# A change to a kernel

A Trainium2 kernel in Tile. Each change is traced through the code before it is run; then its result is given, and at the end why.

## The inputs

From the reference program:

~~~python
D_MODEL = 2048
BATCH = 1
SEQ = 512
DEPTH = 1
MEM_LEN = 256
NORM_EPS = 1e-6
DA_HEADS = 8
DA_QK_DIM = 64
DA_V_DIM = 2 * DA_QK_DIM
DA_WIDTH = DA_HEADS * DA_V_DIM
Q_BLOCK = 128
HG_HEADS = 8
HG_DK = 128
HG_DV = 128
HG_WIDTH = HG_HEADS * HG_DV
HG_CHUNK = 64
MIX_WIDTH = DA_WIDTH + HG_WIDTH
DA_Q_COLS = DA_HEADS * 2 * DA_QK_DIM
DA_K_COLS = DA_HEADS * 2 * DA_QK_DIM
DA_V_COLS = DA_WIDTH
HG_KEY_COLS = HG_HEADS * HG_DK
HG_VAL_COLS = HG_HEADS * HG_DV
IN_SIZES = (DA_Q_COLS, DA_K_COLS, DA_V_COLS, HG_KEY_COLS, HG_KEY_COLS, HG_VAL_COLS, HG_VAL_COLS)
IN_COLS = sum(IN_SIZES)
IN_SPLITS = tuple(int(v) for v in np.cumsum(IN_SIZES)[:-1])
REL_BUCKETS = 32
REL_MAX_DIST = 128
CX_HEADS = 4
CX_HEAD_DIM = 128
CX_WIDTH = CX_HEADS * CX_HEAD_DIM
FFN_HIDDEN = ((8 * D_MODEL // 3 + 255) // 256) * 256
kernel_name = "hymba_style_diffattn_hgrn2_hybrid"
_drawn_inputs = setup_inputs
def setup_inputs(seed: int = 0) -> dict:
    key = jax.random.key(seed)
    ks = jax.random.split(key, 24)
    def w(k, shape, fan_in):
        return jax.random.normal(k, shape, jnp.float32) * fan_in ** -0.5
    def gain(k, shape):
        return 1.0 + 0.02 * jax.random.normal(k, shape, jnp.float32)
    return {
        "x": jax.random.normal(ks[0], (BATCH, SEQ, D_MODEL), jnp.float32),
        "mem": jax.random.normal(ks[1], (BATCH, MEM_LEN, D_MODEL), jnp.float32),
        "w_in": w(ks[2], (DEPTH, D_MODEL, IN_COLS), D_MODEL),
        "w_out": w(ks[3], (DEPTH, MIX_WIDTH, D_MODEL), MIX_WIDTH),
        "w_cq": w(ks[4], (DEPTH, D_MODEL, CX_WIDTH), D_MODEL),
        "w_ckv": w(ks[5], (DEPTH, D_MODEL, 2 * CX_WIDTH), D_MODEL),
        "w_co": w(ks[6], (DEPTH, CX_WIDTH, D_MODEL), CX_WIDTH),
        "w_ffn_in": w(ks[7], (DEPTH, D_MODEL, 2 * FFN_HIDDEN), D_MODEL),
        "w_ffn_out": w(ks[8], (DEPTH, FFN_HIDDEN, D_MODEL), FFN_HIDDEN),
        "mix_pre_g": gain(ks[9], (DEPTH, D_MODEL)),
        "mix_post_g": gain(ks[10], (DEPTH, D_MODEL)),
        "cross_pre_g": gain(ks[11], (DEPTH, D_MODEL)),
        "cross_post_g": gain(ks[12], (DEPTH, D_MODEL)),
        "mem_norm_g": gain(ks[13], (DEPTH, D_MODEL)),
        "ffn_pre_g": gain(ks[14], (DEPTH, D_MODEL)),
        "ffn_post_g": gain(ks[15], (DEPTH, D_MODEL)),
        "da_subln_g": gain(ks[16], (DEPTH, DA_V_DIM)),
        "hg_onorm_g": gain(ks[17], (DEPTH, HG_DV)),
        "lambda_q1": 0.1 * jax.random.normal(ks[18], (DEPTH, DA_QK_DIM), jnp.float32),
        "lambda_k1": 0.1 * jax.random.normal(ks[19], (DEPTH, DA_QK_DIM), jnp.float32),
        "lambda_q2": 0.1 * jax.random.normal(ks[20], (DEPTH, DA_QK_DIM), jnp.float32),
        "lambda_k2": 0.1 * jax.random.normal(ks[21], (DEPTH, DA_QK_DIM), jnp.float32),
        "hg_lb_logits": 0.5 * jax.random.normal(ks[22], (DEPTH, HG_KEY_COLS), jnp.float32),
        "rel_bias": 0.1 * jax.random.normal(ks[23], (REL_BUCKETS, DA_HEADS), jnp.float32),
    }
def setup_inputs(seed=0):
    import zlib
    import numpy as np
    out = dict(_drawn_inputs(seed))
    spreads = {}
    factors = {'mix_post_g': 3.597,
     'cross_pre_g': 4.543,
     'cross_post_g': 13.967,
     'mem_norm_g': 2.948,
     'ffn_pre_g': 10.896,
     'ffn_post_g': 22.075,
     'da_subln_g': 4.352,
     'hg_onorm_g': 6.153}
    for name, (base, spread) in spreads.items():
        noise = np.random.default_rng([zlib.crc32(name.encode()), seed]).standard_normal(out[name].shape)
        drawn = base * np.exp(spread * noise) if base else spread * noise
        out[name] = __import__('jax').numpy.asarray(drawn.astype(out[name].dtype))
    for name, factor in factors.items():
        out[name] = (out[name] * factor).astype(out[name].dtype)
    return out
~~~

## The kernel

This version passes the check below. Parts that the changes do not touch are left out, as marked.

~~~python
import itertools
import math
from contextlib import ExitStack
import numpy as np
import concourse.bass as bass
import concourse.tile as tile
from concourse import mybir
from concourse.masks import make_identity
F32 = mybir.dt.float32
F32R = mybir.dt.float32r
U8 = mybir.dt.uint8
I8 = mybir.dt.int8
U32 = mybir.dt.uint32
AF = mybir.ActivationFunctionType
ALU = mybir.AluOpType
AX = mybir.AxisListType
PSUM = bass.MemoryType.PSUM
DRAM = bass.MemoryType.DRAM
P = 128
S = 512
D = 2048
NT = S // P
NK = D // P
NH = 8
MEM = 256
CXH = 4
FH = 5632
NHID = FH // P
EPS = 1e-6
LAM_INIT = 0.8 - 0.6 * math.exp(-0.0)
DA_SCALE = 64 ** -0.5
CX_SCALE = 128 ** -0.5
NEG = -1e30
FLOOR = 2.0 ** -60
LN_FLOOR = 60.0 * math.log(2.0)
LEVELS = (64, 32, 16, 8, 4, 2)
HS = LEVELS + (1,)
R_QDA, R_KDA, R_VDA, R_F, R_QHG, R_I, R_G = (1024 * i for i in range(7))
C_HGON, C_DASUB, C_LB, C_LAM = 0, 1, 2, 10
NCOL = 10
G_MIXPRE, G_CXPRE, G_MEM, G_FFNPRE = range(4)
G_MIXPOST, G_CXPOST, G_FFNPOST = range(3)
CHUNK = [tuple(512 * c + P * j for j in range(4)) for c in range(4)]
NCH = FH // 512
OUT_GROUPS = (range(0, 3), range(3, 7), range(7, 11))
def unit_plan():
    plan = []
    def a_form(w, col):
        plan.extend(("A", w, (col,), u) for u in range(2))
    def b_form(w, cols, kts):
        kts = tuple(kts)
        plan.extend(("B", w, tuple(cols), kts[i:i + 2]) for i in range(0, len(kts), 2))
# ... lines 53 to 90 left out
def pack_quads(w):
    out = np.zeros((NCH, 4, 4, P, 2, 512), np.float32)
    for c in range(NCH):
        for b in range(4):
            col = (b % 2) * FH + 512 * c
            blk = w[1024 * (b // 2):1024 * (b // 2 + 1), col:col + 512]
            out[c, b] = blk.reshape(4, 2, P, 512).transpose(0, 2, 1, 3)
    return out.reshape(NCH, 4, 4, P, 1024)
def pack_out(w):
    v = w.reshape(NCH, 2, 2, P, 2, 2, 512)
    return np.ascontiguousarray(v.transpose(0, 4, 1, 5, 3, 2, 6)).reshape(NCH, 2, 4, P, 1024)
# ... lines 102 to 116 left out
def level_masks():
    p = np.arange(P)[:, None]
    out = []
    for H in HS:
        n = np.repeat(np.arange(P // (2 * H)), H)
        m = [(p // (2 * H) == n) & ((p // H) % 2 == d) for d in range(2)]
        out.extend(m)
    return np.concatenate(out, axis=1).astype(np.float32)
class Build:
    LA = 2
    def __init__(self, tc, io, plan):
        self.tc, self.nc, self.io, self.plan = tc, tc.nc, io, plan
        self.pos = 0
        self.loaded = 0
        self.ready = {}
        self.hid = {}
        self.sums = {}
        self.dest = {}
        self.ahead = 60
        self.raw = {}
    def _load(self, i):
        if i < len(self.plan) and i not in self.raw:
            t = self.wraw.tile([P, 1024], F32, tag="raw", name=f"raw{i}")
            for sl in self.parts(i):
                self.nc.sync.dma_start(t[:, sl], self.io["w"][i][:, sl])
            self.raw[i] = t
    @staticmethod
    def parts(i):
        return (slice(0, 512), slice(512, 1024)) if i == 0 else (slice(0, 1024),)
    def _split(self, i):
        if i < len(self.plan) and i not in self.ready:
# ... lines 148 to 153 left out
            else:
                hi = self.wsp.tile([P, 1024], F32R, tag="hi", name=f"hi{i}")
                lo = self.wsp.tile([P, 1024], F32R, tag="lo", name=f"lo{i}")
# ... lines 157 to 165 left out
    def unit(self, want):
        i = self.pos
        assert self.plan[i] == want, (i, self.plan[i], want)
        self.pos += 1
        for j in range(i, i + self.LA + 1):
            self._split(j)
        for j in range(i + self.LA + 1, i + self.LA + 3):
            self._load(j)
        return self.ready.pop(i)
    def mm3(self, out, ah, al, bh, bl, start, stop, on=False):
        mm = self.nc.tensor.matmul
        mm(out, ah, bh, start=start, stop=False, skip_group_check=on)
        mm(out, ah, bl, start=False, stop=False, skip_group_check=on)
        mm(out, al, bh, start=False, stop=stop, skip_group_check=on)
    def a_form(self, w, col, hTh, hTl, n=S, t0=0, tick=None):
        ps = self.psA.tile([P, 512], F32, tag="a", name="psa")
# ... lines 182 to 193 left out
    def b_form(self, w, cols, kts, xT, ntok=NT, tok0=0, tick=None, us=None):
        ps = [self.psA.tile([P, 512], F32, tag="a", name="psb4") for _ in range(ntok)]
# ... lines 196 to 213 left out
    def psb(self, name="psb"):
        return self.psB.tile([P, 512], F32, tag="b", name=name)
    def rsqrt_mean(self, ss, n, cols=1, out=None):
        v = self.small.tile([P, 4], F32, tag="rs", name="rs")
        self.nc.vector.tensor_scalar(v[:, :cols], ss, 1.0 / n, EPS, op0=ALU.mult, op1=ALU.add)
        r = self.small.tile([P, 4], F32, tag="rr", name="rr") if out is None else out
        self.nc.gpsimd.tensor_tensor(r[:, :cols], v[:, :cols], self.mhalf[:, :cols], op=ALU.pow)
        return r
    def to_hT(self, t, rows, gain, hTh, hTl, js, pool):
        nc = self.nc
        for j in js:
            ps = self.psb("pst")
            for k in range(4):
                nc.tensor.transpose(ps[:, k * P:(k + 1) * P], rows[j][:, k * P:(k + 1) * P], self.ident)
            for k in range(4):
                self.gain_split(ps[:, k * P:(k + 1) * P], gain, 4 * j + k, hTh[j][:, k, t * P:(t + 1) * P],
                                hTl[j][:, k, t * P:(t + 1) * P])
    def ht_tiles(self, n=S):
        h = [self.ht.tile([P, 4, 512], F32R, tag=f"h{j}", name=f"hTh{j}") for j in range(4)]
        l = [self.ht.tile([P, 4, 512], F32R, tag=f"l{j}", name=f"hTl{j}") for j in range(4)]
        return h, l
    def gain(self, pool, row):
        g = pool.tile([P, D], F32, tag="g", name=f"gain{row}")
        self.nc.sync.dma_start(g, self.io["gains"][row:row + 1, :].broadcast_to([P, D]))
        return g
    def load_rows(self, pool, src, t, tag="x"):
        out = []
        for c in range(4):
            x = pool.tile([P, 512], F32, tag=tag, name="xr")
            self.nc.sync.dma_start(x, src[t * P:(t + 1) * P, 512 * c:512 * c + 512])
            out.append(x)
        return out
    def long_row(self, pool, src, t):
        x = pool.tile([P, 1, D], F32, tag="long", name="long", bufs=4)
        self.nc.sync.dma_start(x[:, 0, :], src[t * P:(t + 1) * P, :])
        return [x[:, 0, :]]
    def square(self, x, ss, c, pool):
        junk = pool.tile(list(x.shape), F32, tag="junk", name="junk", bufs=1)
        self.nc.scalar.activation(junk, x, AF.Square, accum_out=ss[:, c:c + 1])
    def row_rstd(self, rows, pool, out=None, ss=None):
        nc = self.nc
        if ss is None:
            ss = self.small.tile([P, 4], F32, tag="ss", name="ss")
            for c, row in enumerate(rows):
                self.square(row, ss, c, pool)
            ss = ss[:, :len(rows)]
        st = self.small.tile([P, 1], F32, tag="st", name="st")
        nc.vector.reduce_sum(st, ss, axis=AX.X)
        return self.rsqrt_mean(st, D, out=out)[:, 0:1]
    def gain_split(self, x, gain, kt, dh, dl):
        g = self.gcols[:, gain * NK + kt:gain * NK + kt + 1]
        self.nc.scalar.mul(dh, x, g)
        self.nc.vector.scalar_tensor_tensor(dl, x, g, dh.bitcast(F32), op0=ALU.mult, op1=ALU.subtract)
    def owed(self, t, rows, rn, pool):
        nc = self.nc
        r = self.row_rstd(rows, pool, rn[0][:, t:t + 1])
        yield
        dg = self.diagp.tile([P, P], F32, tag="diag", name="diag")
        nc.vector.tensor_scalar(dg, self.ident, r, None, op0=ALU.mult)
        ps = self.psb("psn")
        nc.tensor.matmul(ps[:, :P], self.ones, dg, start=True, stop=True)
        nc.scalar.copy(rn[1][:, t * P:(t + 1) * P], ps[:, :P])
        yield
    def pre_norm(self, t, rows, gain, hT, rn, pool):
        self.to_hT(t, rows, gain, *hT, range(2), pool)
        yield
        self.to_hT(t, rows, gain, *hT, range(2, 4), pool)
        yield
        yield from self.owed(t, rows, rn, pool)
    def gained(self, t, c, row, g, pool):
        if t not in self.sums:
            self.sums[t] = self.small.tile([P, 4], F32, tag="sums", name="sums")
        self.square(row, self.sums[t], c, pool)
        self.nc.vector.tensor_mul(row, row, g[:, 512 * c:512 * c + 512])
    def gained_from(self, t, c, row, ps, g, pool):
        if t not in self.sums:
            self.sums[t] = self.small.tile([P, 4], F32, tag="sums", name="sums")
        with self.tc.high_priority(self.ahead):
            self.square(ps, self.sums[t], c, pool)
            self.nc.vector.tensor_mul(row, ps, g[:, 512 * c:512 * c + 512])
    def post_norm(self, t, rows, res, pool, dst):
        nc = self.nc
        xr = self.load_rows(pool, res, t) if pool is not None else res
        r = self.row_rstd(None, None, ss=self.sums.pop(t))
        yield
        for c in range(4):
            nc.vector.scalar_tensor_tensor(rows[c], rows[c], r, xr[c], op0=ALU.mult, op1=ALU.add)
            nc.sync.dma_start(dst[t * P:(t + 1) * P, 512 * c:512 * c + 512], rows[c])
    def chains(self, ts, rows, gpre, res, dst, hT, pool):
        def one(t):
            yield from self.post_norm(t, rows[t], res, pool, dst)
            yield
            yield from self.pre_norm(t, rows[t], gpre, hT, self.rn, pool)
        return self.in_turn(*(one(t) for t in ts))
    @staticmethod
    def ticker(gen, n=1, every=1):
        calls = itertools.count()
        def tick():
            if next(calls) % every == 0:
                for _ in range(n):
                    next(gen, None)
        return tick
    def constants(self, const, c1, scr):
        nc, io = self.nc, self.io
        cols = const.tile([P, NCOL], F32, name="cols")
        nc.sync.dma_start(cols, io["cols"])
        self.g_on = cols[:, C_HGON:C_HGON + 1]
        self.g_da = const.tile([P, 1], F32, name="g_da")
        nc.vector.tensor_scalar(self.g_da, cols[:, C_DASUB:C_DASUB + 1], 1.0 - LAM_INIT, None, op0=ALU.mult)
        lg = cols[:, C_LB:C_LB + NH]
        mx = scr.tile([P, NH], F32, name="lbmx")
        nc.vector.tensor_copy(mx, lg)
        ex = scr.tile([P, NH], F32, name="lbex")
        nc.vector.tensor_sub(ex, lg, mx)
        nc.scalar.activation(ex, ex, AF.Exp)
        rc = scr.tile([P, NH], F32, name="lbrc")
        nc.vector.reciprocal(rc, ex)
        p0 = scr.tile([P, NH], F32, name="lbp")
        nc.vector.tensor_mul(p0, ex, rc)
        self.lb = const.tile([P, NH], F32, name="lb")
        nc.vector.tensor_sub(self.lb, p0, p0)
        self.lb1 = const.tile([P, NH], F32, name="lb1")
        nc.vector.tensor_scalar(self.lb1, self.lb, -1.0, 1.0, op0=ALU.mult, op1=ALU.add)
        lam = scr.tile([P, 4, 64], F32, name="lamv")
        nc.sync.dma_start(lam, io["lams"].unsqueeze(0).broadcast_to([P, 4, 64]))
        lp = scr.tile([P, 2, 64], F32, name="lamp")
        nc.vector.tensor_mul(lp, lam[:, 0:4:2, :], lam[:, 1:4:2, :])
        ls = scr.tile([P, 2], F32, name="lams")
        nc.vector.reduce_sum(ls, lp, axis=AX.X)
        nc.scalar.activation(ls, ls, AF.Exp)
        self.nlam = const.tile([P, 1], F32, name="nlam")
        nc.vector.tensor_sub(self.nlam, ls[:, 1:2], ls[:, 0:1])
        nc.vector.tensor_scalar(self.nlam, self.nlam, 1.0, -LAM_INIT, op0=ALU.mult, op1=ALU.add)
        masks = c1.tile([P, P * len(HS)], U8, name="masks")
        for i in range(2):
            n = min(512, masks.shape[-1] - 512 * i)
            mf = self.acc.tile([P, 512], F32, tag="acc", name="mf")
# ... lines 351 to 353 left out
    def bias_rows(self, scr, dram):
        nc, io = self.nc, self.io
        rb = scr.tile([33, NH], F32, name="rb")
        nc.vector.memset(rb[32:33, :], 1.0)
        nc.sync.dma_start(rb[0:32, :], io["rel_bias"])
        oh = self.acc.tile([P, 512], F32, tag="acc", name="oh")[:33, :384]
# ... lines 360 to 362 left out
        rt = self.acc.tile([P, 512], F32, tag="acc", name="rt")[:NH, :384]
        nc.vector.tensor_copy(rt, ps[:NH, :384])
        self.rdram = dram.tile([NH, P, 384], F32, name="rdram")
        one = dram.tile([NH, 384], F32, name="rone")
        nc.scalar.dma_start(one, rt)
        nc.scalar.dma_start(self.rdram.rearrange("h p u -> p h u"), one.unsqueeze(0).broadcast_to([P, NH, 384]))
    def start(self, const, c1, scr, xs, dram):
        nc, io = self.nc, self.io
        self.gcols = const.tile([P, 4 * NK], F32, name="gcols")
        nc.sync.dma_start(self.gcols, io["gcols"])
        nc.scalar.preload_act_table_set("natural_log_exp_and_others")
        self.ident = const.tile([P, P], F32, name="ident")
        make_identity(nc, self.ident)
        self.mhalf = const.tile([P, 4], F32, name="mhalf")
        nc.gpsimd.memset(self.mhalf, -0.5)
        self.ones = const.tile([P, P], F32, name="ones")
        nc.gpsimd.memset(self.ones, 1.0)
        self.rn = const.tile([P, NT], F32, name="rcol"), const.tile([P, S], F32, name="rrow")
        self.nr = const.tile([P, NT], F32, name="nrcol")
        hTh, hTl = self.hT = self.ht_tiles()
        xT = []
        def load(u, part=slice(0, 2)):
            if u < NK // 2:
                if u == len(xT):
                    xT.append(xs.tile([P, 2, S], F32, tag="xT", name="xT", bufs=4))
                nc.sync.dma_start(xT[u][:, part, :], io["xT"][u][:, part, :])
# ... lines 389 to 394 left out
        ps = [self.psA.tile([P, 512], F32, tag="a", name="psv") for _ in range(NT)]
# ... lines 396 to 414 left out
        for t in range(NT):
            for _ in norms[t]:
                pass
            v = self.vip.tile([P, 512], F32, tag="vi", name="vi")
# ... lines 419 to 421 left out
    def projections(self, h, hTh, hTl, tick):
        nc, at, R = self.nc, self.at, self.rn[1]
        if h % 2 == 0 and h:
# ... lines 425 to 429 left out
            for t in range(NT):
                v = self.vip.tile([P, 512], F32, tag="vi", name="vi")
# ... lines 432 to 435 left out
        z = at.tile([P, 2, S], F32, tag="z", name="z")
# ... lines 437 to 441 left out
        HALF = (slice(0, 64), slice(64, 128))
        qs = at.tile([P, 2, S], F32R, tag="qda", name="qda")
        ps = self.a_form("w_in", R_QDA + h * P, hTh, hTl, tick=tick)
        y = self.acc.tile([P, S], F32, tag="acc", name="qy")
# ... lines 446 to 449 left out
        ks = at.tile([P, 2, S], F32R, tag="kda", name="kda")
        kl = at.tile([P, 2, S], F32R, tag="kdl", name="kdl")
        ps = self.a_form("w_in", R_KDA + h * P, hTh, hTl, tick=tick)
        y = self.acc.tile([P, S], F32, tag="acc", name="ky")
# ... lines 454 to 460 left out
        qh = at.tile([P, S], F32, tag="qhg", name="qhg", bufs=2)
# ... lines 462 to 465 left out
    def store_cat(self, h, which, make):
        nc = self.nc
        if h < NH - 1:
            c = self.acc.tile([P, 512], F32, tag="acc", name=f"cat{h}{which}")
            make(c)
            self.cat[(h, which)] = c
        else:
            c = self.at.tile([P, 512], F32, tag="M", name=f"cat{h}{which}")
            make(c)
            dh, dl = self.cat_dst(h, which)
            nc.scalar.copy(dh, c)
            nc.vector.tensor_sub(dl, c, dh.bitcast(F32))
    @staticmethod
    def in_turn(*gens):
        gens = list(gens)
        while gens:
            for g in list(gens):
                if next(g, "end") == "end":
                    gens.remove(g)
            yield
    def diff_attention(self, h, r):
        nc, at, small, vv = self.nc, self.at, self.small, r["v"]
        T = at.tile([P, 256], F32, tag="T", name="T")
# ... lines 489 to 492 left out
        oda = at.tile([P, NT, P], F32, tag="o", name="oda")
        sm = small.tile([P, 2, NT], F32, tag="sm", name="sm")
        ssd = small.tile([P, NT], F32, tag="ssd", name="ssd")
        for qt in range(NT):
# ... lines 497 to 499 left out
            for m in range(2):
# ... lines 501 to 504 left out
                nm = small.tile([P, 1], F32, tag="nm", name="nm")
                nc.vector.reduce_max(nm, ps[:, :w], axis=AX.X, negate=True)
                p = at.tile([P, 512], F32, tag="p", name="p", bufs=3)
# ... lines 508 to 513 left out
            cf = small.tile([P, 1], F32, tag="cf", name="cf")
# ... lines 515 to 521 left out
            aT = at.tile([P, 512], F32, tag="aT", name="aT")
# ... lines 523 to 530 left out
        r0 = small.tile([P, NT], F32, tag="r0", name="r0")
# ... lines 532 to 546 left out
    def recurrence(self, h, r):
        nc, at, small = self.nc, self.at, self.small
        z, qh, ii = r["z"], r["qh"], r["i"]
        A = at.tile([P, 2, S], F32, tag="A", name="A")
# ... lines 551 to 559 left out
        kk = at.tile([P, S], F32, tag="kk", name="kk")
        nc.vector.tensor_scalar(kk, f, -1.0, 1.0, op0=ALU.mult, op1=ALU.add)
        yield
        b = at.tile([P, S], F32, tag="b", name="b")
        lf = at.tile([P, S], F32, tag="M", name="lf")
        nc.vector.tensor_scalar(lf, f, FLOOR, None, op0=ALU.max)
        nc.scalar.activation(lf, lf, AF.Ln)
        zm = at.tile([P, S], F32, tag="M", name="zm")
# ... lines 568 to 573 left out
        AT = at.tile([P, NT, P], F32, tag="AT", name="AT")
        nc.gpsimd.memset(AT, 0.0)
        qk = at.tile([P, S], F32, tag="M", name="qk")
        nc.gpsimd.tensor_mul(qk, qh, kk)
        def tl(x, H):
            return x.rearrange("p (n two h) -> p n two h", two=2, h=H)
        def view(x, o, *dims):
            return bass.AP(x.tensor, x.offset + o, [list(x.ap[0])] + [list(d) for d in dims])
        def halves(M, H, first):
            return view(M, P if first else H, (2 * H, S // (2 * H)), (1, H))
        def add_level(H, M):
            ps = self.psb("psl")
            for t in range(0, NT, 2):
                nc.tensor.matmul(ps[:, 64 * t:64 * t + P], M[:, (t + 1) * P:(t + 2) * P],
                                 view(M, t * P + H, (2 * P - H, 2), (2 * H, 64 // H), (1, H)), start=True, stop=True)
            for t in range(0, NT, 2):
                shape = lambda x: x.rearrange("p (d n h) -> p d n h", d=2, h=H)
                nc.vector.copy_predicated(view(AT, t * P + H, (P - H, 2), (2 * H, 64 // H), (1, H)),
                                          shape(self.masks[H]), shape(ps[:, 64 * t:64 * t + P]))
        yield
        for H in LEVELS:
            M = at.tile([P, S + P], F32, tag="M", name="M")
# ... lines 596 to 605 left out
            if H == LEVELS[0]:
                M1 = at.tile([P, S + P], F32, tag="M", name="M1")
# ... lines 608 to 613 left out
                dg = small.tile([P, NT], F32, tag="dg", name="dg")
# ... lines 615 to 617 left out
        kd = at.tile([P, S], F32, tag="M", name="kd")
# ... lines 619 to 625 left out
        kdT = at.tile([P, S], F32, tag="M", name="kdT")
        nc.scalar.copy(kdT[:, :3 * P], pst[:, :3 * P])
        eb = at.tile([P, S], F32, tag="qe", name="eb")
# ... lines 629 to 634 left out
        St = at.tile([P, 3, P], F32, tag="S", name="St")
# ... lines 636 to 648 left out
        og = at.tile([P, NT, P], F32, tag="og", name="og")
        ssg = small.tile([P, NT], F32, tag="ssd", name="ssg")
# ... lines 651 to 669 left out
    def run(self):
        with ExitStack() as st:
            tc = self.tc
            pool = lambda name, bufs=1, **k: st.enter_context(tc.tile_pool(name=name, bufs=bufs, **k))
# ... lines 674 to 680 left out
            self.acc = self.right.enter_context(tc.tile_pool(name="acc", bufs=16, side="right"))
            self.wraw = self.right.enter_context(tc.tile_pool(name="wraw", bufs=3, side="right"))
# ... lines 683 to 685 left out
            self.x1d = dram.tile([S, D], F32, name="x1d")
            self.x2d = dram.tile([S, D], F32, name="x2d")
            self.od = dram.tile([8, 2, NCH, P, 512], F32, name="od")
            with tc.tile_pool(name="c1", bufs=1) as c1, tc.tile_pool(name="vi", bufs=8) as self.vip:
                with tc.tile_pool(name="scr", bufs=1) as scr, tc.tile_pool(name="xs", bufs=2) as xs:
                    self.start(const, c1, scr, xs, dram)
                with tc.tile_pool(name="at", bufs=1) as at:
# ... lines 693 to 711 left out
        def ct(i, t):
            while todo and 2 * todo[0][0] + todo[0][1] < i + 5:
                h, w = todo.pop(0)
                dh, dl = self.cat_dst(h, w)
                c = self.cat.pop((h, w))
                with self.tc.high_priority(self.ahead):
                    nc.scalar.copy(dh, c)
                    nc.vector.tensor_sub(dl, c, dh.bitcast(F32))
            return cth[i // 4][:, i % 4, t * P:(t + 1) * P], ctl[i // 4][:, i % 4, t * P:(t + 1) * P]
# ... lines 721 to 724 left out
        for _ in bg:
            pass
    def out_pass(self, chunks, n, tick, g=None, pool=None):
        nc = self.nc
        for c in chunks:
            ps = self.b_form("w_out", CHUNK[c], self.pairs[:n], self.ct, tick=tick)
            for t in range(NT):
                a = self.acc.tile([P, 512], F32, tag="acc", name="mixed")
                if g is None:
                    nc.scalar.copy(a, ps[t])
                else:
                    self.gained_from(t, c, a, ps[t], g, pool)
                self.rows[t][c] = a
    def mem_norm(self, hT, rn, pool):
        for k in range(0, NK, 2):
            x = pool.tile([P, 2, MEM], F32, tag="x", name="memT")
            self.nc.sync.dma_start(x, self.io["memT"][k // 2])
            for a in range(2):
                h, l = (v[(k + a) // 4][:, (k + a) % 4, :] for v in hT)
                self.gain_split(x[:, a, :], G_MEM, k + a, h, l)
            yield
        for t in range(MEM // P):
            yield from self.owed(t, self.load_rows(pool, self.io["mem"], t), rn, pool)
    def cross(self):
        nc, tc, io = self.nc, self.tc, self.io
        with ExitStack() as st, self.right as rt:
            pool = lambda name, bufs=1: st.enter_context(tc.tile_pool(name=name, bufs=bufs))
            side = lambda name, bufs: rt.enter_context(tc.tile_pool(name=name, bufs=bufs, side="right"))
            af1 = pool("af1")
            cst = st.enter_context(ExitStack())
            cx = cst.enter_context(tc.tile_pool(name="cx", bufs=1))
            kT = [cx.tile([P, MEM], F32, name=f"ckT{h}") for h in range(CXH)]
            vm = [cx.tile([P, 512], F32, name=f"cv{m}") for m in range(2)]
            rm = cx.tile([P, 2], F32, name="rmcol"), cx.tile([P, MEM], F32, name="rmrow")
            gp = side("gp", 1)
            xp = side("xp", 5)
            with tc.tile_pool(name="mp", bufs=1) as mp:
                mh = [mp.tile([P, 4, MEM], F32R, name=f"mh{j}") for j in range(4)]
                ml = [mp.tile([P, 4, MEM], F32R, name=f"ml{j}") for j in range(4)]
# ... lines 764 to 773 left out
                for half in range(2):
                    for c in range(2):
# ... lines 776 to 779 left out
                        for i in range(2):
                            r = self.rows[2 * half + i][c]
                            with tc.high_priority(300):
                                nc.vector.tensor_add(r, r, ps[i])
                            self.gained(2 * half + i, c, r, gpost, xp)
# ... lines 785 to 797 left out
            ca = cst.enter_context(tc.tile_pool(name="ca", bufs=1))
            oTh = [ca.tile([P, S], F32R, name=f"coh{h}") for h in range(CXH)]
            oTl = [ca.tile([P, S], F32R, name=f"col{h}") for h in range(CXH)]
            def attend(h, qx):
                pT = ca.tile([P, 2, S], F32, tag="pT", name="pT")
                pp = []
                for u in range(2):
# ... lines 805 to 808 left out
                    nm = self.small.tile([P, 2], F32, tag="cnm", name="nm")
                    nc.vector.reduce_max(nm, ps, axis=AX.X, negate=True)
                    p = ca.tile([P, 2, MEM], F32, tag="cp", name="cp", bufs=2)
                    sm = self.small.tile([P, 2], F32, tag="csm", name="csm")
# ... lines 813 to 815 left out
                    rc = self.small.tile([P, 2], F32, tag="crc", name="crc")
                    nc.vector.reciprocal(rc, sm)
                    for i in range(2):
                        nc.vector.tensor_scalar(p[:, i, :], p[:, i, :], rc[:, i:i + 1], None, op0=ALU.mult)
                    pp.append(p)
                yield
# ... lines 822 to 836 left out
            for h in range(CXH):
# ... lines 838 to 840 left out
                qx = ca.tile([P, S], F32, tag="qx", name="qx", bufs=2)
                nc.vector.scalar_tensor_tensor(qx, ps, CX_SCALE, self.rn[1], op0=ALU.mult, op1=ALU.mult)
                bg = attend(h, qx)
            gpost = self.gain(gp, G_CXPOST)
            ox = lambda i, t: (oTh[i][:, t * P:(t + 1) * P], oTl[i][:, t * P:(t + 1) * P])
            rows = [[self.acc.tile([P, 512], F32, tag="acc", name="co") for _ in range(4)] for _ in range(NT)]
            keep = [self.ht.tile([P, 2, 1024], F32R, tag=tag, name="wco") for tag in ("h2", "l2", "h3", "l3")]
# ... lines 848 to 851 left out
            ps = [[self.psA.tile([P, 512], F32, tag="a", name="pswo") for _ in range(2)] for _ in range(2)]
            def co(c, kt, hi, lo):
                for t in range(2):
                    self.mm3(ps[c][t], *ox(kt, t), hi, lo, kt == 0, kt == CXH - 1)
                    tick()
# ... lines 857 to 877 left out
            a11, a12 = (af1.tile([P, 8, 256], F32, name=n) for n in ("a11", "a12"))
            def first_half():
                yield from self.in_turn(*(self.operand_rows(t, rows[t], (a11, a12), xp) for t in range(2)))
                yield from self.operand(1, a11, self.ht, ("h0", "l0"))
                yield from self.operand(2, a12, self.ht, ("h1", "l1"))
            bg = first_half()
            for c in (2, 3, 0, 1):
# ... lines 885 to 891 left out
            af2 = st.enter_context(tc.tile_pool(name="af2", bufs=1, reuse_waits="tile"))
            a21, a22, x1 = (af2.tile([P, 8, 256], F32, name=n) for n in ("a21", "a22", "x1"))
            flat = lambda x: x.rearrange("p k t -> p (k t)")
            def second_half():
                yield from self.in_turn(*(self.operand_rows(t, rows[t], (a21, a22), xp) for t in (2, 3)))
                nc.vector.tensor_sub(flat(x1), flat(a22), flat(a21))
                yield from self.operand(5, x1, self.ht, ("h2", "l2"))
                nc.vector.scalar_tensor_tensor(flat(x1), flat(a11), -1.0, flat(x1), op0=ALU.mult, op1=ALU.subtract)
                yield from self.operand(6, x1, self.ht, ("h3", "l3"))
            bg = second_half()
            tick = self.ticker(bg)
            self.bank = {}
            self.early = []
            for c in range(2):
                cols = tuple(range(512 * c, 512 * c + 512, P))
                for p, k0 in ((1, 0), (2, NK // 2)):
                    self.banks(p)
                    for g in range(4):
                        hi, lo = self.unit(("B", "w_ffn_in", cols, (k0 + 2 * g, k0 + 2 * g + 1)))
                        self.product(p, g, hi, lo, tick)
                self.early.append(dict(self.bank))
            for _ in bg:
                pass
            rt.close()
            self.aside = ExitStack()
            self.a2 = self.aside.enter_context(tc.tile_pool(name="a2", bufs=1, side="right", reuse_waits="tile"))
            nc.vector.scalar_tensor_tensor(flat(a12), flat(x1), -1.0, flat(a12), op0=ALU.mult, op1=ALU.subtract)
            nc.vector.tensor_sub(flat(a21), flat(a11), flat(a21))
            for p, x in ((3, a12), (7, a21), (4, a22)):
                for _ in self.operand(p, x, self.a2, (f"h{p}", f"l{p}")):
                    pass
    def operand_rows(self, t, rows, halves, pool):
# ... lines 924 to 927 left out
        for j in range(4):
# ... lines 929 to 931 left out
            for k in range(4):
# ... lines 933 to 935 left out
                if k % 2:
                    nc.vector.tensor_scalar(dst, ps[:, k * P:(k + 1) * P], g, None, op0=ALU.mult)
                else:
                    nc.scalar.mul(dst, ps[:, k * P:(k + 1) * P], g)
            yield
        r = self.row_rstd(rows, pool, self.rn[0][:, t:t + 1])
        nc.vector.tensor_scalar(self.nr[:, t:t + 1], r, -1.0, None, op0=ALU.mult)
        yield
    def operand(self, p, x, pool, tags):
        hi, lo = (pool.tile([P, 8, 256], F32R, tag=tag, name=f"a{p}{tag[0]}") for tag in tags)
        self.A[p] = hi, lo
        for sl in (slice(0, 4), slice(4, 8)):
            self.nc.scalar.copy(hi[:, sl, :], x[:, sl, :])
            self.nc.vector.tensor_sub(lo[:, sl, :], x[:, sl, :], hi[:, sl, :].bitcast(F32))
            yield
    CHAIN = {1: "y", 6: "y", 7: "y", 4: "y", 5: "z", 3: "z", 2: "w"}
    def banks(self, p, last=False):
        which = self.CHAIN[p]
        if last and p == 4:
            self.bank["v"] = [self.psb("psv") for _ in range(2)]
        elif p in (1, 5, 2):
            if which == "y":
                self.bank[which] = [self.psA.tile([P, 512], F32, tag="a", name="psy") for _ in range(2)]
            else:
                self.bank[which] = [self.psb(f"ps{which}") for _ in range(2)]
        return self.bank[which]
    def product(self, p, g, hi, lo, tick=None, n=4, tiles=(0, 1), alone=False):
        bank = self.bank["v" if alone else self.CHAIN[p]]
        ah, al = self.A[p]
        order = [(a, i) for a in range(2) for i in tiles]
        if g == n - 1:
            order = [(a, i) for i in tiles for a in range(2)]
        for a, i in order:
            j = 2 * g + a
            sl = slice(512 * a, 512 * a + 512)
            self.mm3(bank[i], ah[:, j, i * P:(i + 1) * P], al[:, j, i * P:(i + 1) * P], hi[:, sl], lo[:, sl],
                     j == 0 and (alone or p in (1, 5, 2)), j == 2 * n - 1, not alone and p in (6, 7, 4, 3))
            if tick:
                tick()
    SLOT = {1: "0", 2: "1", 5: "2", 6: "3"}
    @staticmethod
    def sequence(n, early, last):
        run = lambda p: [(p, g) for g in range(n)]
        both = [(6, 0)]
        for g in range(1, n):
            both += [(6, g), (3, g - 1)]
        both.append((3, n - 1))
        if early:
            return run(5) + both + run(7) + run(4)
        return run(1) + (run(2) + run(5) + both + run(7) if last else run(5) + both + run(7) + run(2)) + run(4)
    def ffn(self):
        nc, tc, io = self.nc, self.tc, self.io
        NEED = {1: 0, 5: 1, 6: 3, 2: 2}
        rounds = [("in", c, 0, 4) for c in range(NCH)]
        rounds += [("out", gr, cp, len(OUT_GROUPS[gr])) for gr in range(len(OUT_GROUPS)) for cp in range(2)]
        with ExitStack() as st:
            pool = lambda name, bufs=1: st.enter_context(tc.tile_pool(name=name, bufs=bufs, reuse_waits="tile"))
            stage = pool("stage", 16)
            rawp = pool("rawq", 12)
            steps, loads = [], []
            for r, (kind, c, cp, n) in enumerate(rounds):
                for p, g in self.sequence(n, r < 2, r == len(rounds) - 1):
                    need = [NEED[p]] if p in NEED else []
                    if r < 2:
                        need = {5: [0, 1], 4: [2]}.get(p, need)
                    elif r == len(rounds) - 1 and p == 4:
                        need = [2]
                    for b in need:
                        loads.append(io["wq"][c, b, g] if kind == "in" else io["wo"][OUT_GROUPS[c][g], cp, b])
                    steps.append((r, p, g, len(loads)))
            tiles, kept, got, done = [], {}, [0], [0]
            ready, later = [], []
            end = len(rounds) - 1
            def buf():
                return stage.tile([P, 512], F32, tag="st", name="st")
            def load_to(n):
                while len(tiles) < min(n, len(loads)):
                    x = rawp.tile([P, 1024], F32, tag="r", name="q")
                    nc.sync.dma_start(x, loads[len(tiles)])
                    tiles.append(x)
            def take():
                load_to(got[0] + 1)
                x, tiles[got[0]] = tiles[got[0]], None
                got[0] += 1
                return x
            def split(x):
                hi = self.wsp.tile([P, 1024], F32R, tag="hi", name="qh")
                lo = self.wsp.tile([P, 1024], F32R, tag="lo", name="ql")
                nc.scalar.copy(hi, x)
                nc.vector.tensor_sub(lo, x, hi.bitcast(F32))
                ready.append((hi, lo))
            def prep(n):
# ... lines 1028 to 1032 left out
                with tc.high_priority(self.ahead):
                    if p == 1 or (p == 5 and r < 2):
                        kept[0, g] = take()
                    if p == 1:
# ... lines 1037 to 1051 left out
                    elif p == 2:
                        y = take()
                        split(y)
                        if r < end:
                            add(kept[0, g], y)
                    else:
                        x = kept.pop((0, g))
                        if r < 2 or r == end:
                            add(x, take())
                        split(x)
            def step(n):
# ... lines 1063 to 1069 left out
                if r == end and p == 4:
                    last.append(ready.pop(0))
                    if g == units - 1:
                        for i in range(2):
                            for k, w in enumerate(last):
                                self.product(p, k, *w, n=units, tiles=(i,), alone=True)
                else:
                    self.product(p, g, *ready.pop(0), n=units)
            tmp, last = {}, []
            def keep(name, which):
                tmp[name] = [buf() for _ in range(2)]
                for i in range(2):
                    nc.scalar.copy(tmp[name][i], self.bank[which][i])
            def begin(c):
                self.bank = self.early[c]
                with tc.high_priority(self.ahead):
                    keep(f"s1{c}", "y")
                    add_to(f"s1{c}", "w")
            def add_to(name, which):
                for i in range(2):
                    nc.vector.tensor_add(tmp[name][i], tmp[name][i], self.bank[which][i])
            def finish(half, gate, up):
                pst = [self.psb("psh") for _ in range(2)]
                for i in range(2):
                    t = 2 * half + i
                    s = buf() if half else gate[i]
                    nc.scalar.activation(s, gate[i], AF.Silu, scale=self.rn[0][:, t:t + 1])
                    nc.vector.scalar_tensor_tensor(up[i], up[i], self.nr[:, t:t + 1], s, op0=ALU.mult, op1=ALU.mult)
                    for q in range(4):
                        nc.tensor.transpose(pst[q // 2][:, 256 * (q % 2) + P * i:256 * (q % 2) + P * (i + 1)],
# ... lines 1100 to 1106 left out
            def put(p, c, x):
                hi = stage.tile([P, 512], F32R, tag="st", name="oh")
                lo = stage.tile([P, 512], F32R, tag="st", name="ol")
                nc.scalar.copy(hi, x)
                nc.vector.tensor_sub(lo, x, hi.bitcast(F32))
                nc.scalar.dma_start(self.od[p, 0, c], hi.bitcast(F32))
                nc.scalar.dma_start(self.od[p, 1, c], lo.bitcast(F32))
            def operands(c, half):
                if half == 0:
# ... lines 1116 to 1118 left out
                    return
                (a11, a12), (a21, a22) = tmp["a1"], tmp["a2"]
                x = buf()
                nc.vector.tensor_sub(x, a22, a21)
                put(5, c, x)
                yield
                put(4, c, a22)
                yield
                nc.vector.scalar_tensor_tensor(x, a11, -1.0, x, op0=ALU.mult, op1=ALU.subtract)
                put(6, c, x)
                yield
                nc.vector.scalar_tensor_tensor(a12, x, -1.0, a12, op0=ALU.mult, op1=ALU.subtract)
                put(3, c, a12)
                yield
                nc.vector.tensor_sub(a21, a11, a21)
                put(7, c, a21)
            def after_in(r, c, p):
                if p == 1:
# ... lines 1137 to 1151 left out
                elif p == 7:
                    add_to("p5", "y")
                else:
                    tmp["a2"] = finish(1, self.bank["y"], tmp["p5"])
                    later.append(operands(c, 1))
            acc = [[None] * 4 for _ in range(NT)]
            WHERE = {1: (0, 0, "y"), 5: (1, 1, "z"), 6: (0, 1, "y"), 3: (0, 1, "z"), 7: (1, 1, "y"), 2: (0, 0, "w"),
                     4: (1, 0, "y")}
            def after_out(cp, p, last=False):
                if last and p == 7:
                    for i in range(2):
                        with tc.high_priority(self.ahead):
                            nc.vector.tensor_add(acc[2 + i][2], acc[2 + i][2], self.bank["y"][i])
                half, n, which = WHERE[p]
                if last and p == 4:
                    which = "v"
                for i in range(2):
                    t, col = 2 * half + i, 2 * cp + n
                    if acc[t][col] is None:
                        acc[t][col] = buf()
                        nc.scalar.copy(acc[t][col], self.bank[which][i])
                    else:
                        with tc.high_priority(self.ahead):
                            nc.vector.tensor_add(acc[t][col], acc[t][col], self.bank[which][i])
            def fetch(gr, p):
                tags = [k + self.SLOT[p] for k in "hl"] if p in self.SLOT else [f"{k}{p}" for k in "hl"]
                where = self.ht if p in self.SLOT else self.a2
                ch = OUT_GROUPS[gr]
                self.A[p] = tuple(where.tile([P, 8, 256], F32R, tag=tag, name=f"o{p}{tag[0]}") for tag in tags)
                for k in range(2):
                    for u in range(0, len(ch), 2):
                        n = min(2, len(ch) - u)
                        x = rawp.tile([P, 1024], F32, tag="r", name="or")
# ... lines 1185 to 1188 left out
            SIGN = (1, -1, 1, -1)
            def totals():
                for t in range(NT):
                    for col in range(2):
                        total(t, col)
                        yield
            def total(t, col):
                if t not in self.sums:
                    self.sums[t] = self.small.tile([P, 4], F32, tag="sums", name="sums")
                nc.scalar.activation(tmp["junk"][:, :512], acc[t][col], AF.Square,
                                     accum_out=self.sums[t][:, col:col + 1])
                nc.vector.tensor_mul(acc[t][col], acc[t][col], tmp["gain"][:, 512 * col:512 * col + 512])
            def close(t):
                rr = self.row_rstd(None, None, ss=self.sums.pop(t))
                neg = self.small.tile([P, 1], F32, tag="neg", name="neg")
                nc.vector.tensor_scalar(neg, rr, -1.0, None, op0=ALU.mult)
                for col in range(4):
                    x = acc[t][col]
                    nc.vector.scalar_tensor_tensor(x, x, rr if SIGN[col] > 0 else neg[:, 0:1],
                                                   tmp["x2", t][:, 512 * col:512 * col + 512],
                                                   op0=ALU.mult, op1=ALU.add)
                    nc.sync.dma_start(io["out"][t * P:(t + 1) * P, 512 * col:512 * col + 512], x)
            def residual(t, tag):
                tmp["x2", t] = self.ht.tile([P, D], F32, tag=tag, name="x2r")
                nc.sync.dma_start(tmp["x2", t], self.x2d[t * P:(t + 1) * P, :])
            def after_last(p):
                if p == 1:
                    tmp["gain"] = self.ht.tile([P, D], F32, tag="h0", name="gainf")
                    nc.sync.dma_start(tmp["gain"], io["gains"][G_FFNPOST:G_FFNPOST + 1, :].broadcast_to([P, D]))
                    tmp["junk"] = self.ht.tile([P, D], F32, tag="l0", name="junkf")
# ... lines 1219 to 1239 left out
            begin(1)
            begin(0)
            for n, (r, p, g, _) in enumerate(steps):
                if n and r == 1 and steps[n - 1][0] == 0:
                    self.bank = self.early[1]
                step(n)
                kind, c, cp, units = rounds[r]
# ... lines 1247 to 1249 left out
                if g == units - 1:
                    if kind == "in":
                        after_in(r, c, p)
                        if c == NCH - 1:
                            fetch(0, p)
                    else:
                        after_out(cp, p, r == end)
                        if r == end:
# ... lines 1258 to 1262 left out
    def b_form_in(self, psp, w, cols, kts, xT):
        keep, self.psA = self.psA, _Retag(psp, "b")
        try:
            return self.b_form(w, cols, kts, xT)
        finally:
            self.psA = keep
class _Retag:
    def __init__(self, pool, tag):
        self.pool, self.tag = pool, tag
    def tile(self, shape, dt, tag=None, name=None):
        return self.pool.tile(shape, dt, tag=self.tag, name=name)
class tc_at:
    BUFS = {"M": 3}
    def __init__(self, pool):
        self.pool = pool
    def tile(self, shape, dt, tag, name, bufs=None):
        return self.pool.tile(shape, dt, tag=tag, name=name, bufs=bufs or self.BUFS.get(tag, 1))
_W = ("w_in", "w_out", "w_cq", "w_ckv", "w_co", "w_ffn_in")
_GPRE = ("mix_pre_g", "cross_pre_g", "mem_norm_g", "ffn_pre_g")
_GPOST = ("mix_post_g", "cross_post_g", "ffn_post_g")
_L = ("lambda_q1", "lambda_k1", "lambda_q2", "lambda_k2")
def kernel(**inputs):
# ... lines 1285 to 1306 left out
    io = {k: nc.dram_tensor(f"in_{k}", v.shape, mybir.dt.from_np(v.dtype), kind="ExternalInput").ap()
          for k, v in arrays.items()}
    io["out"] = nc.dram_tensor("out_0", (S, D), F32, kind="ExternalOutput").ap()
    with tile.TileContext(nc) as tc:
        Build(tc, io, plan).run()
    r = run_bass_kernel_spmd(nc, [{f"in_{k}": v for k, v in arrays.items()}], core_ids=[0])
    return r.results[0]["out_0"].reshape(1, S, D)
~~~

## The check

Each version is built for the chip and then run in the instruction-level simulator with its race detector on. The run must end, and the outputs must be finite and agree with the reference within bounds. A version can fail by a data race, a semaphore race, a deadlock, NaN or inf, wrong values, a read of memory that it has not written, or a refusal by the build. The simulator fills memory that was never written with NaN and refuses most reads of bytes that still belong to an earlier tile. Tile gives a tile its slot at its first write; tiles of one tag take their slots in the order in which the code first writes them, while other ready work may be reordered; a deadlock over slots is found when the kernel is built. The race detector takes semaphore waits and drains, with what follows from them, as order. Queue order serves between TensorE's matmuls and transposes, except in the row-tile case below; on another engine it does not order a compute instruction's write after an earlier compute instruction's read, whatever the distance. It also counts as data races, when nothing orders them, two engines on one PSUM bank and 32-partition quadrant, reads included; two matmuls from different row tiles of one tiling mode into one bank and quadrant; and two Pool instructions in which different Q7 cores both read or both write the same 16 partitions, the cores being counted from each operand's start partition. A wait on an engine's compute instruction covers its earlier compute instructions. Most reads of SBUF or PSUM bytes last written under another tensor's name are refused, padding included.

## Change 1, to the kernel above

~~~diff
--- before.py
+++ after.py
@@ -898,6 +898,10 @@
                 yield from self.operand(5, x1, self.ht, ("h2", "l2"))
                 nc.vector.scalar_tensor_tensor(flat(x1), flat(a11), -1.0, flat(x1), op0=ALU.mult, op1=ALU.subtract)
                 yield from self.operand(6, x1, self.ht, ("h3", "l3"))
+                nc.vector.scalar_tensor_tensor(flat(a12), flat(x1), -1.0, flat(a12), op0=ALU.mult, op1=ALU.subtract)
+                yield
+                nc.vector.tensor_sub(flat(a21), flat(a11), flat(a21))
+                yield
             bg = second_half()
             tick = self.ticker(bg)
             self.bank = {}
@@ -915,8 +919,6 @@
             rt.close()
             self.aside = ExitStack()
             self.a2 = self.aside.enter_context(tc.tile_pool(name="a2", bufs=1, side="right", reuse_waits="tile"))
-            nc.vector.scalar_tensor_tensor(flat(a12), flat(x1), -1.0, flat(a12), op0=ALU.mult, op1=ALU.subtract)
-            nc.vector.tensor_sub(flat(a21), flat(a11), flat(a21))
             for p, x in ((3, a12), (7, a21), (4, a22)):
                 for _ in self.operand(p, x, self.a2, (f"h{p}", f"l{p}")):
                     pass
@@ -991,7 +993,11 @@
         with ExitStack() as st:
             pool = lambda name, bufs=1: st.enter_context(tc.tile_pool(name=name, bufs=bufs, reuse_waits="tile"))
             stage = pool("stage", 16)
-            rawp = pool("rawq", 12)
+            few, many = pool("rawl", 2), pool("rawq", 10)
+            slots = [0]
+            def raw(name):
+                slots[0] += 1
+                return (many if (slots[0] - 1) % 12 < 10 else few).tile([P, 1024], F32, tag="r", name=name)
             steps, loads = [], []
             for r, (kind, c, cp, n) in enumerate(rounds):
                 for p, g in self.sequence(n, r < 2, r == len(rounds) - 1):
@@ -1010,7 +1016,7 @@
                 return stage.tile([P, 512], F32, tag="st", name="st")
             def load_to(n):
                 while len(tiles) < min(n, len(loads)):
-                    x = rawp.tile([P, 1024], F32, tag="r", name="q")
+                    x = raw("q")
                     nc.sync.dma_start(x, loads[len(tiles)])
                     tiles.append(x)
             def take():
@@ -1030,7 +1036,7 @@
                 r, p, g, upto = steps[n]
                 load_to(upto + 4)
                 add = lambda x, y: nc.vector.tensor_add(x, x, y)
-                with tc.high_priority(self.ahead):
+                with tc.high_priority(250 if n < 4 else self.ahead):
                     if p == 1 or (p == 5 and r < 2):
                         kept[0, g] = take()
                     if p == 1:
@@ -1082,7 +1088,7 @@
                     nc.scalar.copy(tmp[name][i], self.bank[which][i])
             def begin(c):
                 self.bank = self.early[c]
-                with tc.high_priority(self.ahead):
+                with tc.high_priority(250 if c == 0 else 0):
                     keep(f"s1{c}", "y")
                     add_to(f"s1{c}", "w")
             def add_to(name, which):
@@ -1181,7 +1187,7 @@
                 for k in range(2):
                     for u in range(0, len(ch), 2):
                         n = min(2, len(ch) - u)
-                        x = rawp.tile([P, 1024], F32, tag="r", name="or")
+                        x = raw("or")
                         nc.sync.dma_start(x[:, :512 * n].rearrange("p (c n) -> p c n", n=512),
                                           self.od[p, k, ch[u]:ch[u] + n].rearrange("c p n -> p c n"))
                         nc.scalar.copy(self.A[p][k][:, 2 * u:2 * (u + n), :].rearrange("p a t -> p (a t)"),
@@ -1237,8 +1243,9 @@
                     for t in range(2, 4):
                         total(t, 2)
                         close(t)
+            begin(0)
             begin(1)
-            begin(0)
+            self.bank = self.early[0]
             for n, (r, p, g, _) in enumerate(steps):
                 if n and r == 1 and steps[n - 1][0] == 0:
                     self.bank = self.early[1]
~~~

### Trace

1. Diff, in order.
   - `second_half`: two VectorE operations (writes `a12` from `x1`, and `a21` from `a11`) move into the generator, with a `yield` after each.
   - After `rt.close()`: the same two operations are removed.
   - `ffn`: pool `rawq` of 12 slots becomes `rawl` (2) plus `rawq` (10), both tag "r". `raw(name)` picks the pool by a counter mod 12.
   - `load_to` and `fetch`: use `raw`.
   - `prep`: priority 250 for `n < 4`.
   - `begin`: priority 250 for c 0, otherwise 0.
   - Start: `begin(0)`, `begin(1)`, then `self.bank = self.early[0]`.

2. Moved algebra. Does `x1` hold the same value at its new read? It becomes `a22 - a21`, is read by operand 5, becomes `-a11 - x1`, and is read by operand 6. Then comes `a12 = -x1 - a12`. Nothing writes `x1` between that point and the old position. `a21 = a11 - a21` follows the only earlier read of `a21`, which fed `x1`. The values are unchanged.

3. Could `a12` be overwritten before `operand(2, a12, ...)` has read it? The drain of `first_half` is in lines partly left out. Product 2 reads `self.A[2]` in the same loop that ticks `second_half`, and the accesses are traced on the tile, so the write waits for earlier reads. `for _ in bg: pass` drains the generator before operands 3, 7 and 4 read `a12`, `a21` and `a22`. These are fp32 SBUF operands on VectorE, all at partition 0. Closed by that drain.

4. Space: 12 slots of 4096 bytes before, and 2 + 10 slots of 4096 bytes after. There is no growth.

5. `begin` order. Stage buffers for `s10` are now written before those for `s11`: 2 + 2 of 16. Formerly the last call left `self.bank` at `early[0]`; now the explicit assignment does so, and `steps` still switches to `early[1]` at round 1. `keep` copies "y" and `add_to` adds "w", both from the bank dictionary set inside `begin`. ScalarE and VectorE accesses to these banks are ordered through the PSUM tiles. Priorities change order among ready work only. Closed by `self.bank = self.early[0]`.

6. Load indices, counted from 0, which is also the counter value minus one.
   - Round 0: p 5 needs [0, 1], giving 0..7 with b0 at 0, 2, 4, 6 and b1 at 1, 3, 5, 7. p 6 gives b3 at 8..11. p 4 gives b2 at 12..15.
   - Round 1: 16..31 by the same pattern.
   - Round 2 (`early` false, not last): order 1, 5, 6/3, 7, 2, 4. b0 is 32..35, b1 36..39, b3 40..43, b2 44..47.
   
   The small pool receives indices with index mod 12 in {10, 11}: 10, 11, 22, 23, 34, 35, 46, 47.

7. First trips of the small pool. Tiles 10 and 11 are b3 of groups 2 and 3 in round 0. Tiles 22 and 23 are b0 and b1 of group 3 in round 1, so they wait for round 0's b3 to be finished with. That needs nothing from round 1. Tiles 34 and 35 wait for tiles 22 and 23, which end by round 1's p 4 at the latest: `x = kept.pop((0, g))`, `add(x, take())`, `split(x)`. Round 1's p 4 takes 28..31 from the large pool (28 mod 12 = 4). The needed data is available, so no cycle here.

8. Middle trip, round 2. Tiles 34 and 35 come through `if p == 1 ...: kept[0, g] = take()` for g 2 and 3. They stay in `kept` until p 4 pops them. Large pool at p 6: b0 32, 33, b1 36..39 and b3 40..43 make at most 10, which fits. Does p 2 fit?
   - Group 0 takes 44 and group 1 takes 45, both large pool. If p 7 is the last use of b1 and b3, slots are free.
   - Group 2 takes 46, small pool. Its two slots hold 34 and 35, which are `kept[0, 2]` and `kept[0, 3]`.

9. Who releases 34 or 35? For p 2, the printed lines are `y = take()`, `split(y)`, `if r < end: add(kept[0, g], y)`. For p 4: `x = kept.pop((0, g))`, then `split(x)`. With r = 2, `r < end` holds.
   - The last reader of 34 is `split(x)` at p 4, g 2. It reads what `add(kept[0, 2], y)` wrote, and y is tile 46.
   - The last reader of 35 is `split(x)` at p 4, g 3, after `add(kept[0, 3], y)` with y tile 47.
   - Tile 46's DMA is its first write and needs a slot of `rawl`, so it needs 34 or 35 released. Tile 47 is written after 46 in the same tag.
   
   So 46 waits on 34 or 35; 34 waits on 46; 35 waits on 47, which comes after 46. This is a cycle.

10. Does the single pool of 12 have the same cycle? There tile 46 can take any released slot. After p 7 the b1 and b3 tiles 36..43 can be gone, leaving eight slots besides 32..35. The split removes that freedom: slots freed in `rawq` cannot serve `rawl`. If slots instead followed a strict rotation, 44 would already wait on 32 in the old code with the same dependency. So the old code's passing fits either a free choice of slot or a rebinding of `kept[0, g]` in the left-out lines of `prep`.

11. That rebinding is the doubt. Lines 1037 to 1051 could move the running sum into b1's or b3's tile and let b0 go after p 7; then 46 would find a slot. No printed line does so. The printed lines make `kept[0, g]` the b0 tile and accumulate into it by `add(x, y)` in place. The Trainium skill's Tile page has slots allocated from a free pool, but does not say which free slot a tile takes.

12. `fetch` uses `raw("or")`. Each such tile is written by a DMA and read at once by `nc.scalar.copy`; it holds nothing long. Round 2's cycle would come earlier. Part of `fetch` is left out.

13. Weighing. The moved algebra, the order of `begin` and the space all close. The two-slot pool, given b0 groups 2 and 3 of round 2 and then asked for b2 groups 2 and 3 while both are still held, produces a wait that the printed lines do not resolve. The priorities do not alter it, since it is a data dependency. A cycle over slots would be found when the kernel is built. The forecast is a deadlock, with the left-out part of `prep` as the main reservation.

Verdict before the run: it deadlocks (chance of passing: 36 in 100).

### Result

The version deadlocked.

~~~text
DeadlockException: Deadlock detected!
Tile q_11065 (needed by I-11066, InstDMACopy from kernel.py::1020) is waiting for a slot of tag 'r' of pool 'rawl' (bufs=2); all of that tag's slots are held by q_10757, q_10776.
Tile q_11508 (needed by I-11509, InstDMACopy from kernel.py::1020) is waiting for a slot of tag 'r' of pool 'rawq' (bufs=10); all of that tag's slots are held by q_10717, q_10736, q_11224, q_11243, q_11264, q_11285, q_11400, q_11418, q_11456, q_11484.
If the tiles on a line above must be live at the same time, raise bufs= for their tag or give some of them another tag.
  line 1317, in kernel: with tile.TileContext(nc) as tc:
~~~

## Trying a fix

Step 9 found it. `q_11065` is likely load 46; `q_10757` and `q_10776`, holding `rawl`, are likely kept loads 34 and 35. `q_11508` stalls behind. No `kept[0, g]` tile may sit in `rawl`; quarters 2 and 3 of groups 2 and 3 can.

~~~diff
--- before.py
+++ after.py
@@ -995,8 +995,6 @@
             stage = pool("stage", 16)
             few, many = pool("rawl", 2), pool("rawq", 10)
-            slots = [0]
-            def raw(name):
-                slots[0] += 1
-                return (many if (slots[0] - 1) % 12 < 10 else few).tile([P, 1024], F32, tag="r", name=name)
+            def raw(name, small=False):
+                return (few if small else many).tile([P, 1024], F32, tag="r", name=name)
             steps, loads = [], []
             for r, (kind, c, cp, n) in enumerate(rounds):
@@ -1008,5 +1006,6 @@
                         need = [2]
                     for b in need:
-                        loads.append(io["wq"][c, b, g] if kind == "in" else io["wo"][OUT_GROUPS[c][g], cp, b])
+                        src = io["wq"][c, b, g] if kind == "in" else io["wo"][OUT_GROUPS[c][g], cp, b]
+                        loads.append((b in (2, 3) and g > 1, src))
                     steps.append((r, p, g, len(loads)))
             tiles, kept, got, done = [], {}, [0], [0]
@@ -1017,6 +1016,7 @@
             def load_to(n):
                 while len(tiles) < min(n, len(loads)):
-                    x = raw("q")
-                    nc.sync.dma_start(x, loads[len(tiles)])
+                    small, src = loads[len(tiles)]
+                    x = raw("q", small)
+                    nc.sync.dma_start(x, src)
                     tiles.append(x)
             def take():
~~~

At the peak of a four-group round, `rawq` holds four b0, four b1 and two b3 tiles, exactly 10; `rawl` holds the other two b3 tiles. Those end by p 7, so b2 follows without needing a kept slot. Loads 10 and 11 still open `rawl`, and space is unchanged. The risk is the zero slack in `rawq` with the `fetch` tiles, plus left-out uses in `prep`; a pass is likely. Chance of passing: 85 in 100.

The patched version passed the check.

The build and the run confirm that sending b0 and b1 to `rawq` removes the cycle; the patched version was not run on a chip. The patch cures the fault. "No `kept[0, g]` tile may sit in `rawl`" is too strong: load 22, a kept b0 tile, sat there in round 1 without harm, and the cycle also needs a later load, such as 46, in the same pool. "Those end by p 7" leans on left-out lines of `prep`. The rotation over 12 slots is given up: `fetch` tiles now use `rawq` alone.

## Why change 1 failed

The rule comes from the check's slot behaviour and the message: a tile gets its slot at its first write, and only from its own pool and tag. A held tile whose last use needs a later tile of the same pool closes a cycle once no other slot of that pool can be freed.

Before the change the single `rawp` of 12 slots protected these lines, since the b2 loads could use slots freed by b1 and b3 tiles.

On a chip. The build stops while the instructions are being ordered, so no program exists and nothing reaches a chip.

The trace in hindsight. Step 9 decided it, on the indices of steps 6 and 8, which hold when recounted: 34 and 46 are both 10 mod 12, and 35 and 47 both 11. Steps 9 and 11 leaned on left-out lines of `prep`, step 3 on an unseen drain and step 12 on part of `fetch`. The result settles step 11's doubt, since the tiles that fit b0 were still held. The `rawq` wait, which the trace did not foresee, likely follows from the first. The patch also changes which tiles use `rawq`, so its pass clears the moved algebra, the order of `begin` and the priorities, but does not test the old placement further.

To carry over. When one pool is split into several, list which tiles fall into each pool and check whether its slots can all be held by tiles that are released only after a later tile of the same pool has been loaded.
